# A change to a kernel

A Trainium2 kernel in Tile. Each change is traced through the code before it is run; then its result is given, and at the end why.

## The inputs

From the reference program:

~~~python
D_MODEL = 4096
BATCH = 1
SEQ = 256
DEPTH = 1
HEAD_DIM = 128
N_HEADS = D_MODEL // HEAD_DIM
N_HEADS_A = N_HEADS // 2
N_HEADS_B = N_HEADS - N_HEADS_A
D_A = N_HEADS_A * HEAD_DIM
D_B = N_HEADS_B * HEAD_DIM
D_MIX = D_A + D_B
DILATED_PATTERNS = ((128, 1), (512, 4), (2048, 16))
Q_BLOCK = 128
NSA_KV_HEADS = 2
NSA_GROUP = N_HEADS_B // NSA_KV_HEADS
D_KV_B = NSA_KV_HEADS * HEAD_DIM
CMP_BLOCK = 32
CMP_STRIDE = 16
CMP_HIDDEN = 2 * HEAD_DIM
SLC_BLOCK = 64
SLC_TOP = 16
SLC_LOCAL = 2
WIN_B = 512
NORM_EPS = 1e-6
kernel_name = 'hybrid_dilated_nsa_block'
_drawn_inputs = setup_inputs
def setup_inputs(seed: int = 0) -> dict:
    key = jax.random.key(seed)
    ks = jax.random.split(key, 14)
    d_in = sum(_in_widths())
    f = CMP_BLOCK * HEAD_DIM
    nrm = jax.random.normal
    return {
        'x': nrm(ks[0], (BATCH, SEQ, D_MODEL), jnp.float32),
        'norm_g': 1.0 + 0.02 * nrm(ks[1], (DEPTH, D_MODEL), jnp.float32),
        'w_in': nrm(ks[2], (DEPTH, D_MODEL, d_in), jnp.float32) * D_MODEL ** -0.5,
        'cmp_k_pe': 0.1 * nrm(ks[3], (DEPTH, CMP_BLOCK, HEAD_DIM), jnp.float32),
        'cmp_k_w1': nrm(ks[4], (DEPTH, f, CMP_HIDDEN), jnp.float32) * f ** -0.5,
        'cmp_k_w2': nrm(ks[5], (DEPTH, CMP_HIDDEN, HEAD_DIM), jnp.float32) * CMP_HIDDEN ** -0.5,
        'cmp_v_pe': 0.1 * nrm(ks[6], (DEPTH, CMP_BLOCK, HEAD_DIM), jnp.float32),
        'cmp_v_w1': nrm(ks[7], (DEPTH, f, CMP_HIDDEN), jnp.float32) * f ** -0.5,
        'cmp_v_w2': nrm(ks[8], (DEPTH, CMP_HIDDEN, HEAD_DIM), jnp.float32) * CMP_HIDDEN ** -0.5,
        'out_g_a': 1.0 + 0.02 * nrm(ks[9], (DEPTH, D_A), jnp.float32),
        'out_g_b': 1.0 + 0.02 * nrm(ks[10], (DEPTH, D_B), jnp.float32),
        'w_out': nrm(ks[11], (DEPTH, D_MIX, D_MODEL), jnp.float32) * D_MIX ** -0.5,
        'final_g': 1.0 + 0.02 * nrm(ks[12], (D_MODEL,), jnp.float32),
    }
def setup_inputs(seed=0):
    import zlib
    import numpy as np
    out = dict(_drawn_inputs(seed))
    spreads = {}
    factors = {'norm_g': 3.205,
     'cmp_k_pe': 8.0,
     'out_g_a': 30.867,
     'out_g_b': 32.096,
     'final_g': 8.297,
     'cmp_v_pe': 5.465}
    for name, (base, spread) in spreads.items():
        noise = np.random.default_rng([zlib.crc32(name.encode()), seed]).standard_normal(out[name].shape)
        drawn = base * np.exp(spread * noise) if base else spread * noise
        out[name] = jnp.asarray(drawn.astype(out[name].dtype))
    for name, factor in factors.items():
        out[name] = (out[name] * factor).astype(out[name].dtype)
    return out
~~~

## The kernel

This version passes the check below. Parts that the changes do not touch are left out, as marked.

~~~python
import math
from collections import deque
from contextlib import ExitStack
import numpy as np
import concourse.bass as bass
import concourse.tile as tile
from concourse import mybir
from concourse._compat import with_exitstack
F32 = mybir.dt.float32
F32R = mybir.dt.float32r
BF16 = mybir.dt.bfloat16
AF = mybir.ActivationFunctionType
OP = mybir.AluOpType
AX = mybir.AxisListType
P = 128
SEQ = 256
NT = SEQ // P
DM = 4096
KT = DM // P
HD = 128
NH = 16
DH = NH * HD
CW = 512
G4 = 4
NG = KT // G4
NCHUNK = 26
OUT_AT = [(i * CW, CW) for i in range(7)] + [(7 * CW, CW // 2), (7 * CW + CW // 2, CW // 2)]
W_KW = 22 * CW
W_GATE = 27 * CW
NGATE = 48
NC = 15
CST, CBL = 16, 32
Q = 32
HID = 256
EPS = 1e-6
WARM = 13
NKP = KT // 2
FAST = [1, 0, 1, 1, 0, 1, 1, 0, 1, 1, 0, 1, 0, 1, 0, 0]
FIRST = [0, 0, 1, 1, 0, 1, 1, 0, 1, 1, 0, 1, 0, 1, 0, 0]
SCALE = HD ** -0.5
BIG = 3.0e38
SLOPES = [float(np.exp2(np.float32(-8.0 * (h + 1) / NH))) for h in range(NH)]
SPAN = P + 2 * P
CP = 16
O_W, O_W0, O_C, O_S = 0, P, 2 * P, 2 * P + CP
N_B = O_S + 2 * P
N_B0 = 2 * P + CP
N_CONST = 2 * SPAN + N_B0 + N_B + P
def _constants():
    i = np.arange(P)[:, None]
    blocks = []
    for name in ("da", "mult"):
        for m in range(NT):
            d = (m * P + i) - np.arange((m + 1) * P)[None, :]
            c = ((d >= 0) & (d <= 128)) * 1.0
            c = c + ((d >= 0) & (d % 4 == 0)) + ((d >= 0) & (d % 16 == 0))
            blocks.append(np.where(c > 0, d, BIG) if name == "da" else c)
    keys = np.arange(P)
    ends = np.where(np.arange(CP) < NC, np.arange(CP) * CST + CBL - 1, 10 * SEQ)
    for m in range(NT):
        cols = [keys, ends, keys] if m == 0 else [P + keys, keys, ends, keys, P + keys]
        d = (m * P + i) - np.concatenate(cols)[None, :]
        blocks.append(np.where(d >= 0, d, BIG))
    blocks.append(np.eye(P))
    return np.concatenate(blocks, 1).astype(np.float32)
@with_exitstack
def hybrid_trunk(ctx: ExitStack, tc: tile.TileContext, a: dict):
    nc = tc.nc
    PS = bass.MemoryType.PSUM
    def opened(stack, name, bufs, **kw):
        return stack.enter_context(tc.tile_pool(name=name, bufs=bufs, reuse_waits="tile", **kw))
# ... lines 72 to 74 left out
    room = {}
    def mm3(out, lh, ll, rh, rl, start=True, stop=True):
        nc.tensor.matmul(out, lh, rh, start=start, stop=False)
        nc.tensor.matmul(out, lh, rl, start=False, stop=False)
        nc.tensor.matmul(out, ll, rh, start=False, stop=stop)
    def split_to(h, l, src, scale=None):
        if scale is None:
            nc.scalar.activation(h, src, AF.Copy)
            nc.vector.tensor_sub(l, src, h.bitcast(F32))
        else:
            nc.scalar.activation(h, src, AF.Copy, scale=scale)
            nc.vector.scalar_tensor_tensor(l, src, scale, h.bitcast(F32), op0=OP.mult, op1=OP.subtract)
    def rsqrt_mean(out, ss, width):
        t = room["work"].tile(list(out.shape), F32, name="rsq")
        nc.vector.tensor_scalar(t, ss, 1.0 / width, EPS, op0=OP.mult, op1=OP.add)
        nc.gpsimd.tensor_tensor(out, t, nhalf[:, : out.shape[1]], op=OP.pow)
    g_in = cst.tile([P, KT], F32, name="g_in")
    nhalf = cst.tile([P, 2], F32, name="nhalf")
    nc.vector.memset(nhalf, -0.5)
    ones = cst.tile([P, 1], F32, name="ones")
    nc.vector.memset(ones, 1.0)
    ident = cst.tile([P, P], F32, name="ident")
    g_out = cst.tile([P, KT], F32, name="g_out")
    K = {}
    QK = 8
    xh, xl = [], []
    x_raw = {}
    def load_xT(piece):
        q, half = divmod(piece, 2)
        if half == 0:
            xh.append(big.tile([P, QK, SEQ], F32R, name=f"xh{q}", tag="x", bufs=8))
            xl.append(big.tile([P, QK, SEQ], F32R, name=f"xl{q}", tag="x", bufs=8))
        t = x_raw[piece] = room["o"].tile([P, G4, SEQ], F32, name="xp", tag="o", bufs=8)
# ... lines 108 to 111 left out
                    nc.sync.dma_start(g_in, a["norm_g"])
        elif piece == 1:
            for j in range(0, G4, 2):
                nc.sync.dma_start(t[:, j : j + 2], a["xT"][piece, :, j : j + 2])
        else:
            nc.sync.dma_start(t, a["xT"][piece])
    def split_x(k):
        (q, i), (piece, j) = divmod(k, QK), divmod(k, G4)
        split_to(xh[q][:, i], xl[q][:, i], x_raw[piece][:, j], g_in[:, k : k + 1])
    x_nat = {}
    ssx = cst.tile([P, NT, 4], F32, name="ssx")
    def load_x_nat(i):
        m, q = divmod(i, 4)
        t = x_nat[i] = room["work"].tile([P, DM // 4], F32, name="xn", tag="xn", bufs=4)
        nc.sync.dma_start(t, a["x"][m * P : (m + 1) * P, q * DM // 4 : (q + 1) * DM // 4])
    def square_x(i):
        m, q = divmod(i, 4)
        t = x_nat.pop(i)
        nc.scalar.activation(t, t, AF.Square, accum_out=ssx[:, m, q : q + 1])
    rstd = cst.tile([P, NT], F32, name="rstd")
    def token_rms():
        s = room["work"].tile([P, NT], F32, name="ss")
        nc.vector.reduce_sum(s, ssx, axis=AX.X)
        rsqrt_mean(rstd, s, DM)
    sops = {}
    def add_blocks(s, a11, a12, a21, a22):
        nc.vector.scalar_tensor_tensor(s[:, 0], a21, -1.0, a22, op0=OP.mult, op1=OP.subtract)
        nc.vector.scalar_tensor_tensor(s[:, 1], s[:, 0], -1.0, a11, op0=OP.mult, op1=OP.subtract)
        nc.vector.tensor_tensor(s[:, 2], a11, a21, op=OP.subtract)
        nc.vector.tensor_tensor(s[:, 3], a12, s[:, 1], op=OP.subtract)
    minus_g = cst.tile([P, KT], F32, name="minus_g")
    def sum_blocks(i):
        if not FAST[i]:
            return
        k = 2 * i
        r1, r2 = x_raw[i // 2][:, k % G4], x_raw[i // 2][:, k % G4 + 1]
        a22 = room["work"].tile([P, P], F32, name="a22", tag="a22")
        nc.scalar.activation(a22, r2[:, P:], AF.Copy, scale=g_in[:, k + 1 : k + 2])
        s = sops[i] = room["work"].tile([P, 4, P], F32, name="st", tag="st")
        m1 = minus_g[:, k : k + 1]
        nc.vector.scalar_tensor_tensor(s[:, 0], r1[:, P:], m1, a22, op0=OP.mult, op1=OP.subtract)
        nc.vector.scalar_tensor_tensor(s[:, 1], r1[:, :P], m1, s[:, 0], op0=OP.mult, op1=OP.subtract)
        nc.vector.tensor_tensor(s[:, 2], a22, s[:, 1], op=OP.subtract)
        nc.vector.scalar_tensor_tensor(s[:, 3], r2[:, :P], g_in[:, k + 1 : k + 2], s[:, 1], op0=OP.mult, op1=OP.subtract)
    def split_sums(i):
        if FAST[i]:
            s = sops[i]
            t = room["sums"].tile([P, 2, 4, P], F32R, name=f"sum{i}")
            split_to(t[:, 0], t[:, 1], s)
            sops[i] = t
    def sums():
        nc.vector.tensor_scalar_mul(minus_g, g_in, -1.0)
        fast = [i for i in range(NKP) if FAST[i]]
        for n in range(len(fast) + 1):
            if n < len(fast):
                sum_blocks(fast[n])
            if n > 0:
                split_sums(fast[n - 1])
            yield
    tasks = deque()
    def advance():
        while tasks:
            t = tasks.popleft()
            try:
                next(t)
                tasks.appendleft(t)
                return
            except StopIteration:
                pass
    units = []
    chunks = []
    def add_chunk(srcs, width, lhs, done, before=None, pace=0.5):
        chunks.append((width, lhs, done, before, pace))
        n = KT // len(srcs)
        for g, src in enumerate(srcs):
            units.append((src, width, g * n, n, len(chunks) - 1))
    staged, splitted = {}, {}
    def stage_unit(u):
        src, width, k0, n, c = units[u]
        t = room["stage"].tile([P, n, width], F32, name="w", tag="w")
        if room["first"] and u == 0:
            for j, e in ((0, 1), (1, 2), (2, 4)):
                nc.scalar.dma_start(t[:, j:e], src[:, j:e])
        elif room["first"] and u < 4:
            for j in range(0, n, 2):
                nc.sync.dma_start(t[:, j : j + 2], src[:, j : j + 2])
        else:
            nc.sync.dma_start(t, src)
        staged[u] = t
    def split_unit(u, half):
# ... lines 202 to 204 left out
        h = room["split"].tile([P, n, width], F32R, name="wh", tag="wh")
        l = room["split"].tile([P, n, width], F32R, name="wl", tag="wl")
# ... lines 207 to 215 left out
    LOOK, LOOK_HELD = 2, 4
    def split_held(u, half, i):
        t = staged[u]
        n, width = 4, units[u][1]
        if i < 5:
            hl = room["held"].tile([P, 2, n, width], F32R, name="ehl", tag="ehl", bufs=5)
            h, l = hl[:, 0], hl[:, 1]
        else:
            h = room["split"].tile([P, n, width], F32R, name="eh", tag="wh")
            l = room["split"].tile([P, n, width], F32R, name="el", tag="wl")
        split_to(h, l, t[:, half * n : (half + 1) * n])
        splitted[u, half] = (h, l)
    hooks = {}
    def warm_up():
        idle = room["work"].tile([P, CW], BF16, name="idle", tag="st")
        nc.vector.memset(idle, 0.0)
        warm = room["psm"].tile([P, CW], F32, name="warm", tag="ps")
        for _ in range(WARM):
            nc.tensor.matmul(warm, idle[:, :P], idle, start=True, stop=True)
        first = room["work"].tile([P, 1], F32, name="first", bufs=1)
        nc.scalar.activation(first, ones, AF.Exp)
    def run_stream(begin=None, last=False, ordered=None):
        subs = [(u, s) for u in range(len(units)) for s in range(2)]
        n_st = n_sp = 0
        credit = 0.0
        ps = None
        first = room["first"]
        held_chunk = len(chunks) - 1 if last else None
        held = len(subs) - 8 if last else len(subs)
        for i, (u, s) in enumerate(subs):
            while True:
                if n_st < len(units) and n_st <= u + (2 if i else 0):
                    if first and n_st < 8:
                        load_xT(n_st)
# ... lines 250 to 256 left out
                    if first and n_st == 6:
                        early_loads()
                elif n_sp < len(subs) and n_sp <= i + (LOOK_HELD if n_sp >= held else LOOK) and subs[n_sp][0] < n_st:
                    if units[subs[n_sp][0]][4] == held_chunk:
                        if n_sp == len(subs) - 8:
                            open_held()
                        split_held(*subs[n_sp], n_sp - len(subs) + 8)
                    else:
                        split_unit(*subs[n_sp])
# ... lines 266 to 280 left out
            if k0 == 0 and s == 0:
                if before:
                    before()
                ps = [room["acc"].tile([P, CW], F32, name="acc", tag="acc") for _ in range(NT)]
            if c == held_chunk:
                wh, wl = splitted[u, s]
                for j in range(n):
                    h, l = lhs(k0 + n * s + j, 0)
                    mm3(ps[0][:, :width], h, l, wh[:, j], wl[:, j], start=(i == len(subs) - 8 and j == 0),
                        stop=(i == len(subs) - 1 and j == n - 1))
                for _ in range(2):
                    advance()
                continue
            wh, wl = splitted.pop((u, s))
            for j in range(n):
                k = k0 + n * s + j
                for m in range(NT):
                    h, l = lhs(k, m)
                    mm3(ps[m][:, :width], h, l, wh[:, j], wl[:, j], start=(k == 0), stop=(k == KT - 1))
                if k == KT - 1:
                    done(ps)
                if (c, k) in hooks:
                    hooks[c, k]()
                credit = min(credit + pace * width / CW, 2.0)
                while credit >= 1.0 and tasks:
                    credit -= 1.0
                    advance()
        if not last:
            return
        while tasks:
            advance()
        done(ps, 0)
        for i, (u, s) in enumerate(subs[-8:]):
            wh, wl = splitted.pop((u, s))
            k0, n = units[u][2:4]
            n //= 2
            for j in range(n):
                h, l = lhs(k0 + n * s + j, 1)
                mm3(ps[1][:, :width], h, l, wh[:, j], wl[:, j], start=(i == 0 and j == 0), stop=(i == 7 and j == n - 1))
        done(ps, 1)
    B12, B22, B11, B21 = range(4)
    T3, T1, T2, T4 = range(4)
    IN_PLACES, IN_BANKS = ("f0", "t", "w", "p", "f1"), ("p5", "p1", "p2", "p4", "p6", "p7", "p3", "e")
    OUT_PLACES, OUT_BANKS = ("f1", "t", "p", "f0", "w"), ("p7", "p1", "p6", "p5", "p4", "p2", "p3", "e")
    def run_pairs(w_src, dcs, lhs_of, sops, begin, places, names, out=False, later={}):
        fast, plain = [[i for i in range(NKP) if FAST[i] == f] for f in (1, 0)]
        plain.append(fast.pop())
        steps = [(0, (fast if f else plain).pop(0), f) for f in FIRST]
        steps += [(d, i, FAST[i]) for d in range(1, len(dcs)) for i in range(NKP)]
        N = len(steps)
        place, prev, used = [], [], {"f0": -3, "f1": -2, "p": -1}
        for n, (d, i, f) in enumerate(steps):
            x = "p" if not f and used["p"] <= n - 2 else min(("f0", "f1"), key=used.get)
            place.append(x)
            prev.append(used[x])
            used[x] = n
        LOADS = 3
        hl = {}
        for x in places:
            if x == "t":
                sums_b = room["pairs"].tile([P, 4, CW], F32, name="bt")
            elif x == "w":
                raw = [room["pairs"].tile([P, 4, CW], F32, name=f"bw{i}") for i in range(LOADS)]
            else:
                hl[x] = room["pairs"].tile([P, 2, 4 if x == "p" else 7, CW], F32R, name="b" + x)
        def load(n):
            if n < N:
                d, i, _ = steps[n]
                w, (g, half) = raw[n % LOADS], divmod(i, 2)
                ks = slice(2 * half, 2 * half + 2)
                c0, c1 = dcs[d][0]
                nc.sync.dma_start(w[:, B11 : B21 + 1], w_src[c0, g][:, ks])
                nc.sync.dma_start(w[:, B12 : B22 + 1], w_src[c1, g][:, ks])
        def split_blocks(n):
            w, t = raw[n % LOADS], sums_b
            h, l = hl[place[n]][:, 0], hl[place[n]][:, 1]
            if steps[n][2]:
                nc.scalar.activation(h[:, :3], w[:, B22:], AF.Copy)
                nc.vector.tensor_tensor(t[:, T3 : T1 + 1], w[:, B22 : B11 + 1],
                                        w[:, B12 : B12 + 1].to_broadcast([P, 2, CW]), op=OP.subtract)
                nc.scalar.activation(h[:, 3:5], t[:, T3 : T1 + 1], AF.Copy)
                nc.vector.tensor_add(t[:, T2], w[:, B22], t[:, T1])
                nc.vector.tensor_sub(t[:, T4], w[:, B21], t[:, T2])
                nc.scalar.activation(h[:, 5:], t[:, T2:], AF.Copy)
                nc.vector.tensor_sub(l[:, :3], w[:, B22:], h[:, :3].bitcast(F32))
                nc.vector.tensor_sub(l[:, 3:], t, h[:, 3:].bitcast(F32))
            else:
                split_to(h[:, :4], l[:, :4], w)
            load(n + LOADS)
        def block(i, row, col):
            return lhs_of(2 * i + col, row)
        def put_sums(d, ps, banks):
            dst = [scratch(dcs[d][1][c])[:, m] for c, m in ((0, 0), (1, 0), (0, 1), (1, 1))]
            for b in banks:
                t = room["parts"].tile([P, CW], F32, name="parts", tag="parts", bufs=8)
                nc.scalar.activation(t, ps[b], AF.Copy)
                for c in {"p1": (0, 1, 2, 3), "p5": (1, 3), "p6": (1, 2, 3), "p7": (2, 3),
                          "p2": (0,), "p3": (1,), "p4": (2,), "e": (3,)}[b]:
                    if b == "p1" and not out:
                        nc.gpsimd.dma_start(dst[c], t)
                    else:
                        nc.gpsimd.dma_start(dst[c], t, accum_op=OP.add)
        kept, resid = {}, {}
        def part():
            return room["parts"].tile([P, CW], F32, name="parts", tag="parts", bufs=8)
        def load_residual(d):
            for c, m in ((0, 0), (1, 0), (0, 1), (1, 1)):
                t = resid[f"c{m + 1}{c + 1}"] = part()
                c0 = dcs[d][0][c] * CW
                nc.gpsimd.dma_start(t, a["x"][m * P : (m + 1) * P, c0 : c0 + CW])
        def keep_first(ps):
            t = kept["c11"] = part()
            nc.scalar.activation(t, ps["p1"], AF.Copy)
            for x, y, bank in (("c12", "c11", "p6"), ("c21", "c12", "p7"), ("c22", "c21", "p5")):
                t = kept[x] = part()
                nc.vector.tensor_add(t, kept[y], ps[bank])
            nc.vector.tensor_add(kept["c12"], kept["c12"], ps["p5"])
            for x in resid:
                nc.vector.tensor_add(kept[x], kept[x], resid[x])
        def keep_rest(ps):
            for x, bank in (("c12", "p3"), ("c11", "p2"), ("c21", "p4"), ("c22", "e")):
                nc.vector.tensor_add(kept[x], kept[x], ps[bank])
            return kept
        split = 0
        def split_on(n):
            nonlocal split
            while split < N and split <= n + 3 and prev[split] <= n:
                split_blocks(split)
                split += 1
        for n in range(LOADS):
            load(n)
        for split in range(2):
            split_blocks(split)
        split = 2
        begin()
        split_on(-1)
        for n, (d, i, f) in enumerate(steps):
            if n % NKP == 0:
                ps = {b: room["banks"].tile([P, CW], F32, name=b) for b in names} if d == 0 else dict(ps)
                started = set()
            if out and d == len(dcs) - 1 and n % NKP == NKP // 2:
                load_residual(d)
            h, l = hl[place[n]][:, 0], hl[place[n]][:, 1]
            def product(bank, lhs, b, end=False):
                mm3(ps[bank], *lhs, h[:, b], l[:, b], start=bank not in started, stop=end)
                started.add(bank)
            if f:
                s = lambda j: (sops[i][:, 0, j], sops[i][:, 1, j])
                e = not any(k for _, _, k in steps[n + 1 : n - n % NKP + NKP])
                raws, sums = -B22, 3
                for bank, lhs, b in (
# ... lines 432 to 434 left out
                ):
                    product(bank, lhs, b, e and bank in ("p1", "p5", "p6", "p7"))
                if e and d == len(dcs) - 1:
                    keep_first(ps)
                elif e:
                    put_sums(d, ps, ("p1", "p7", "p5", "p6"))
            else:
                e = n % NKP == NKP - 1
                for bank, row, cols in (("p3", 0, (B12, B22)), ("p2", 0, (B11, B21)), ("p4", 1, (B11, B21)), ("e", 1, (B12, B22))):
                    for col, b in enumerate(cols):
                        product(bank, block(i, row, col), b, e and col == 1)
                if e and d == len(dcs) - 1:
                    return lambda: keep_rest(ps)
                if e:
                    put_sums(d, ps, ("p3", "p2", "p4", "e"))
# ... lines 450 to 452 left out
    def x_lhs(k, m):
        q, j = divmod(k, QK)
        return xh[q][:, j, m * P : (m + 1) * P], xl[q][:, j, m * P : (m + 1) * P]
    st = {}
    scr = {}
    def scratch(key, width=CW):
        if key not in scr:
            scr[key] = dram.tile([P, NT, width], F32, name=f"scr_{key}")
        return scr[key]
    def fetch(key, width=CW):
        t = room["zq"].tile([P, NT, width], F32, name="fetched", tag="qk", bufs=2)
        nc.sync.dma_start(t, scratch(key))
        return t
    def divide(t):
        for m in range(NT):
            nc.vector.tensor_scalar_mul(t[:, m], t[:, m], rstd[:, m : m + 1])
    def evict_away(key, width=CW):
        def done(ps):
            t = room["ev"].tile([P, NT, width], F32, name="away", tag="ev", bufs=3)
            for m in range(NT):
                nc.scalar.activation(t[:, m], ps[m][:, :width], AF.Copy, scale=rstd[:, m : m + 1])
            nc.sync.dma_start(scratch(key, width), t)
        return done
    def split_values(src):
        v = room["work"].tile([P, NT, 4, 2, HD], F32R, name="va", tag="n", bufs=2)
        for m in range(NT):
            split_to(v[:, m, :, 0], v[:, m, :, 1], src[:, m].rearrange("p (j d) -> p j d", j=4), rstd[:, m : m + 1])
        return v
    def transposed(src, key, scale=None):
        if key == "ka":
            hl = room["work"].tile([P, 2, 4, SEQ], F32R, name="kaT", tag="n", bufs=2)
            h, l = hl[:, 0], hl[:, 1]
        else:
            h = room["work"].tile([P, 4, SEQ], F32R, name=key + "Th", tag="qTh", bufs=1)
            l = room["work"].tile([P, 4, SEQ], F32R, name=key + "Tl", tag="qTl", bufs=1)
        for pair in range(2):
            pt = room["psm"].tile([P, 2, NT, P], F32, name="pt", tag="ps")
# ... lines 490 to 499 left out
    def o_tiles(which):
        if which not in o_sb:
            o_sb[which] = [room["o"].tile([P, NT, DH // 2], F32, name=f"o_{which}{q}", tag="o", bufs=4) for q in range(2)]
            o_sb["ss" + which] = cst.tile([P, NT, 4], F32, name="ss" + which)
        return o_sb[which]
    def o_at(which, c0, n):
        q, at = divmod(c0, DH // 2)
        return o_tiles(which)[q][:, :, at : at + n]
    def split_psum(pt, n, nm):
        h = room["work"].tile([P, CW], F32R, name=nm + "h", tag="pTh", bufs=2)
        l = room["work"].tile([P, CW], F32R, name=nm + "l", tag="pTl", bufs=2)
        split_to(h[:, :n], l[:, :n], pt[:, :n])
        return h, l
    def pipeline(units, stages, at):
        for t in range(len(units) + at[-1]):
            for f, d in reversed(list(zip(stages, at))):
                if 0 <= t - d < len(units):
                    f(units[t - d])
            yield
            yield
    def attend_a(hg):
        vsrc, qsrc = st.pop("va"), st.pop("qa")
        v = split_values(vsrc)
        ksrc = fetch(f"k{hg}")
# ... lines 524 to 537 left out
        o_tiles("a")
        parts = [slice(0, P), slice(P, SPAN)]
        live = {}
        def scores(j):
            s = room["psm"].tile([P, SPAN], F32, name="s", tag="ps")
            mm3(s[:, :P], qh[:, j, :P], ql[:, j, :P], kh[:, j, :P], kl[:, j, :P])
            mm3(s[:, P:], qh[:, j, P:], ql[:, j, P:], kh[:, j], kl[:, j])
            n = room["zq"].tile([P, SPAN], F32, name="n", tag="zt", bufs=4)
            nc.vector.scalar_tensor_tensor(n, K["DA"], SLOPES[hg * 4 + j], s, op0=OP.mult, op1=OP.subtract)
            mn = room["work"].tile([P, NT], F32, name="mn", tag="mn", bufs=4)
            den = room["work"].tile([P, NT], F32, name="den", tag="den", bufs=4)
            for m in range(NT):
                nc.vector.tensor_reduce(mn[:, m : m + 1], n[:, parts[m]], axis=AX.X, op=OP.min)
            for m in range(NT):
                nc.scalar.activation(n[:, parts[m]], n[:, parts[m]], AF.Exp, bias=mn[:, m : m + 1], scale=-1.0)
                nc.vector.scalar_tensor_tensor(n[:, parts[m]], n[:, parts[m]], 1.0, K["MULT"][:, parts[m]],
                                               op0=OP.mult, op1=OP.mult, accum_out=den[:, m : m + 1])
            rden = room["work"].tile([P, NT], F32, name="rden", tag="rden", bufs=4)
            nc.vector.reciprocal(rden, den)
            live[j] = (n, rden)
        def turn(j):
            n, rden = live[j]
            pt = room["psm"].tile([P, SPAN], F32, name="pt", tag="ps")
            for b in range(3):
                nc.tensor.transpose(pt[:, b * P : (b + 1) * P], n[:, b * P : (b + 1) * P], ident)
            live[j] = (*split_psum(pt, SPAN, "pa"), rden)
        def values(j):
            ph, pl, rden = live.pop(j)
            head = hg * 4 + j
            po = room["pso"].tile([P, NT, 2, HD], F32, name="po", tag="po")
# ... lines 568 to 573 left out
            t = room["work"].tile([P, NT, 2, HD], F32, name="ot", tag="c3", bufs=1)
# ... lines 575 to 579 left out
    def square_sums(which, hg):
        for m in range(NT):
            junk = room["zq"].tile([P, CW], F32, name="junk", tag="zt", bufs=4)
            nc.scalar.activation(junk, o_at(which, hg * CW, CW)[:, m], AF.Square,
                                 accum_out=o_sb["ss" + which][:, m, hg : hg + 1])
    def rms_of(which):
        s = room["work"].tile([P, NT], F32, name="so")
        nc.vector.reduce_sum(s, o_sb["ss" + which], axis=AX.X)
        r = cst.tile([P, NT], F32, name="ro" + which)
        rsqrt_mean(r, s, DH)
        o_sb["r" + which] = r
    yh, yl, turned = [None] * 4, [None] * 4, set()
    waiting, finished, gated = [("a", 0)], set(), set()
    def gate(which, i, sz):
        r = o_sb["r" + which]
        for m in range(NT):
            ys = o_at(which, i * CW, CW)[:, m]
            nc.vector.scalar_tensor_tensor(ys, ys, r[:, m : m + 1], sz[m], op0=OP.mult, op1=OP.mult)
        gated.add((which, i))
        yield
    def mixer_done(which):
# ... lines 601 to 605 left out
        def load():
            z = todo.pop(0)
            sz = [room["zq"].tile([P, CW], F32, name="sz", tag="zt", bufs=4) for m in range(NT)]
            for m in range(NT):
                nc.sync.dma_start(sz[m], scratch(f"z{z[0]}{z[1]}")[:, m])
            loaded.append((z, sz))
        load()
        if todo:
            load()
        for _ in range(3):
            yield
        while loaded:
            z, sz = loaded.popleft()
            for m in range(NT):
# ... lines 620 to 625 left out
    def gate_z(which, i):
        def done(ps):
            sz = [room["zq"].tile([P, CW], F32, name="sz", tag="zt", bufs=4) for m in range(NT)]
            last = which in finished and "b" in finished
            for m in range(NT):
                nc.scalar.activation(sz[m], ps[m], AF.Silu if last else AF.Copy, scale=rstd[:, m : m + 1])
            if last:
                tasks.appendleft(gate(which, i, sz))
            else:
                for m in range(NT):
                    nc.sync.dma_start(scratch(f"z{which}{i}")[:, m], sz[m])
                waiting.append((which, i))
        return done
    def turn_y(which, f0):
        q, j0 = divmod(f0 + (NH if which == "b" else 0), QK)
        if yh[q] is None:
            yh[q] = big.tile([P, QK, SEQ], F32R, name=f"yh{q}", tag="x", bufs=8)
            yl[q] = big.tile([P, QK, SEQ], F32R, name=f"yl{q}", tag="x", bufs=8)
        pt = room["psm"].tile([P, 2, NT, P], F32, name="pt", tag="ps")
        n = [o_at(which, (f0 + j) * P, P) for j in range(2)]
        for j in range(2):
            for m in range(NT):
                nc.tensor.transpose(pt[:, j, m], n[j][:, m], ident)
        k = q * QK + j0
        for j in range(2):
            nc.scalar.activation(n[j], pt[:, j], AF.Copy, scale=g_out[:, k + j : k + j + 1])
        n = o_at(which, f0 * P, 2 * P).rearrange("p m (j t) -> p j m t", j=2)
        h, l = [x[q][:, j0 : j0 + 2].rearrange("p j (m t) -> p j m t", m=NT) for x in (yh, yl)]
        split_to(h, l, n)
        turned.update((k, k + 1))
        yield
    y_sops = {}
    def sum_y(which, f0):
        i = (f0 + (NH if which == "b" else 0)) // 2
        if FAST[i]:
            n = o_at(which, f0 * P, 2 * P)
            s = room["res0"].tile([P, 4, P], F32, name="st", tag="st", bufs=2)
            add_blocks(s, n[:, 0, :P], n[:, 0, P:], n[:, 1, :P], n[:, 1, P:])
            yield
            t = y_sops[i] = room["sums"].tile([P, 2, 4, P], F32R, name=f"ysum{i}")
            split_to(t[:, 0], t[:, 1], s)
        yield
    B = {}
    def open_b():
        B["gates"] = room["work"].tile([P, NT, NGATE], F32, name="gates", bufs=1)
        B["kch"] = room["work"].tile([P, 2, CP], F32R, name="kch", bufs=1)
        B["kcl"] = room["work"].tile([P, 2, CP], F32R, name="kcl", bufs=1)
        B["vc3"] = room["work"].tile([3 * Q, 2, HD], F32R, name="vc3", bufs=1)
    w1, small = {}, {}
    def load_w1(i):
        if i < 8:
            w1[i] = room["o"].tile([P, 2 * 4, HID], F32, name="w1", tag="o", bufs=4)
            nc.sync.dma_start(w1[i], a[f"cmp_{'kv'[i // 4]}_w1"][i % 4])
    def load_small(which):
        pe = room["work"].tile([P, CBL], F32, name="pe", tag="pe", bufs=2)
        nc.sync.dma_start(pe, a[f"cmp_{'kv'[which]}_pe"])
        w2 = room["zq"].tile([P, 2, HD], F32, name="w2", tag="zt", bufs=4)
        nc.sync.dma_start(w2, a[f"cmp_{'kv'[which]}_w2"])
        small[which] = pe, w2
    def compress(t, which):
        tT = room["zq"].tile([P, 2, NT, P], F32, name="cT", tag="zt", bufs=4)
        pt = room["psm"].tile([P, 2, NT, P], F32, name="pt", tag="ps")
        for g in range(2):
            for m in range(NT):
                c0 = which * 2 * HD + g * HD
                nc.tensor.transpose(pt[:, g, m], t[:, m, c0 : c0 + HD], ident)
        nc.scalar.activation(tT, pt, AF.Copy)
        if which == 1:
            st["va"], st["qa"] = fetch("v0"), fetch("q0")
        pe, w2 = small.pop(which)
        w2h = room["work"].tile([P, 2, HD], F32R, name="w2h", tag="pTh", bufs=2)
        w2l = room["work"].tile([P, 2, HD], F32R, name="w2l", tag="pTl", bufs=2)
        yield
        bhl = room["o"].tile([P, CBL, 2, 2, NC], F32R, name="bhl", tag="o", bufs=4)
        bt = room["work"].tile([P, CBL, 2, NC], F32, name="bt", tag="qTh", bufs=1)
# ... lines 701 to 708 left out
        ph = room["pso"].tile([4 * NC, 2, HID], F32, name="ph", tag="po")
        ready = {}
        for grp in range(9):
            if grp < 8:
                w = room["work"].tile([P, 2, 4, HID], F32R, name="w1hl", tag="n", bufs=2)
# ... lines 714 to 720 left out
            if grp > 0:
                w = ready.pop(grp - 1)
                for j in range(4):
                    l = (grp - 1) * 4 + j
# ... lines 725 to 727 left out
        halves = room["work"].tile([4 * NC, HID], F32, name="halves", tag="pTh", bufs=2)
# ... lines 729 to 731 left out
        pt = room["psm"].tile([P, 2, 2, 2 * NC], F32, name="pt", tag="ps")
# ... lines 733 to 735 left out
        x = room["work"].tile([P, 2, 2 * NC], F32, name="gx", tag="gx", bufs=1)
        u = room["work"].tile([P, 2, 2 * NC], F32, name="gu", tag="gu", bufs=1)
# ... lines 738 to 745 left out
        hh = room["work"].tile([P, 2, 2 * NC], F32R, name="hh", tag="hh", bufs=1)
        hl = room["work"].tile([P, 2, 2 * NC], F32R, name="hl", tag="hl", bufs=1)
# ... lines 748 to 751 left out
        if which == 0:
            pk = room["psm"].tile([P, 2, NC], F32, name="pk", tag="ps")
# ... lines 754 to 756 left out
            kc = room["work"].tile([P, 2, CP], F32, name="kc", tag="kc", bufs=1)
# ... lines 758 to 760 left out
        else:
            for g in range(2):
                wide = room["zq"].tile([P, 2, 3, Q], F32, name="wide", tag="zt", bufs=4)
# ... lines 764 to 766 left out
                rh = room["work"].tile([P, 2, 3 * Q], F32R, name="rh", tag="pTh", bufs=2)
                rl = room["work"].tile([P, 2, 3 * Q], F32R, name="rl", tag="pTl", bufs=2)
                split_to(rh, rl, wide.rearrange("p f i c -> p f (i c)"))
                pv = room["psm"].tile([3 * Q, HD], F32, name="pv", tag="ps")
# ... lines 771 to 775 left out
    def start_b():
        for s in "hl":
            st["kT" + s] = room["kv"].tile([P, 2, N_B], F32R, name="kT" + s, tag="kT" + s)
        v = room["kv"].tile([P, 2, NT, 2, 2 * HD], F32R, name="vB", tag="v")
# ... lines 780 to 782 left out
        def put_k(br, t):
            pt = room["psm"].tile([P, 2, NT, P], F32, name="pt", tag="ps")
            for g in range(2):
                for m in range(NT):
                    nc.tensor.transpose(pt[:, g, m if br == 0 else 1 - m], t[:, m, g * HD : (g + 1) * HD], ident)
            at = O_S if br == 0 else O_W
            split_to(st["kTh"][:, :, at : at + SEQ], st["kTl"][:, :, at : at + SEQ],
                     pt.rearrange("p g m t -> p g (m t)"))
        def put_v(br, t):
            split_to(st["vBh"][:, :, br], st["vBl"][:, :, br], t)
        sel, kw = st.pop("sel"), st.pop("kw")
        put_k(1, kw)
        divide(sel)
# ... lines 796 to 808 left out
    def attend_b(hg):
        for _ in range(0 if hg else 3):
            yield
        qb = st.pop("qb")
        divide(qb)
        yield
# ... lines 815 to 827 left out
    def attend_half(hg, m):
# ... lines 829 to 835 left out
        n = room["work"].tile([P, 4, N_B + CP], F32, name="nb", tag="n", bufs=2)
# ... lines 837 to 840 left out
        den = room["work"].tile([P, 4, 2], F32, name="den", tag="den", bufs=4)
        live = {}
        def scores(j):
            for a0, a1 in cuts:
                s = room["psm"].tile([P, a1 - a0], F32, name="s", tag="ps")
                mm3(s, qh[:, j, ms], ql[:, j, ms], kh[:, g, a0:a1], kl[:, g, a0:a1])
                nc.vector.scalar_tensor_tensor(n[:, j, a0:a1], K["DB"][m][:, a0 - lo : a1 - lo], SLOPES[hg * 4 + j], s,
                                               op0=OP.mult, op1=OP.subtract)
            mn = room["work"].tile([P, 2], F32, name="mn", tag="mn", bufs=4)
            nc.vector.tensor_reduce(mn, both[:, j], axis=AX.X, op=OP.min)
            for i, sec in enumerate(sections):
                nc.scalar.activation(n[:, j, sec], n[:, j, sec], AF.Exp, bias=mn[:, 1 - i : 2 - i], scale=-1.0,
                                     accum_out=den[:, j, i : i + 1])
        def shares(j):
            nc.vector.reciprocal(den[:, j : j + 2], den[:, j : j + 2])
            nc.vector.tensor_mul(den[:, j : j + 2], den[:, j : j + 2], gt[:, j : j + 2, 1:3])
        def weigh(j):
            for i, sec in enumerate(sections):
                nc.vector.tensor_scalar_mul(n[:, j, sec], n[:, j, sec], den[:, j, i : i + 1])
        def compressed():
            c = n[:, :, O_C:O_S]
            mc = room["work"].tile([P, 4], F32, name="mc", tag="mc", bufs=2)
            dc = room["work"].tile([P, 4], F32, name="dc", tag="dc", bufs=2)
# ... lines 864 to 872 left out
            c3 = live["c"] = room["work"].tile([P, 4, 3, Q], F32, name="c3", tag="c3", bufs=1)
# ... lines 874 to 880 left out
        def turn(i):
            at, rows, _, vl = blocks[i]
            pt = room["psm"].tile([P, 4, P], F32, name="pt", tag="ps")
# ... lines 884 to 889 left out
            h = room["work"].tile([P, CW], F32R, name="pbh", tag="pTh", bufs=2)
# ... lines 891 to 895 left out
            else:
                l = room["work"].tile([P, CW], F32R, name="pbl", tag="pTl", bufs=2)
                split_to(h, l, flat)
                live["p", i] = (h, l)
        def values(i):
            if i == 0:
                live["o"] = room["pso"].tile([P, CW], F32, name="po", tag="po")
            _, _, vh, vl = blocks[i]
            ph, pl = live.pop(("p", i))
            if vl is None:
                nc.tensor.matmul(live["o"], vh, ph, start=False, stop=False)
            else:
                mm3(live["o"], vh, vl, ph, pl, start=i == 0, stop=i == len(blocks) - 1)
        for j in range(5):
            if j < 4:
# ... lines 911 to 918 left out
            yield
        for i in range(len(blocks) + 1):
            if i < len(blocks):
                turn(i)
            if i > 0:
                values(i - 1)
            yield
        oT = room["zq"].tile([P, 4, P], F32, name="oT", tag="zt", bufs=4)
        nc.scalar.activation(oT.rearrange("p j t -> p (j t)"), live["o"], AF.Copy)
        yield
        pt = room["psm"].tile([P, 4, P], F32, name="pt", tag="ps")
# ... lines 930 to 933 left out
        junk = room["zq"].tile([P, CW], F32, name="junk", tag="zt", bufs=4)
        nc.scalar.activation(junk, flat, AF.Square, accum_out=ss[:, m, hg : hg + 1])
        yield
    def y_lhs(k, m):
        while k not in turned:
            advance()
        q, j = divmod(k, QK)
        return yh[q][:, j, m * P : (m + 1) * P], yl[q][:, j, m * P : (m + 1) * P]
    res = {}
    NOUT = 9
    ssr = cst.tile([P, NT, NOUT], F32, name="ssr")
    def load_x(pool, i):
        c0, width = OUT_AT[i]
        xr = room[pool].tile([P, NT, width], F32, name="xr", tag="xr", bufs=1 if i == 0 else 2)
        nc.gpsimd.dma_start(xr, a["x"][:, c0 : c0 + width].rearrange("(m p) c -> p m c", p=P))
        return xr
    def load_gf(pool, width):
        gf = room[pool].tile([P, width], F32, name="gf", bufs=1)
        src = a["final_g"]
        nc.gpsimd.dma_start(gf, bass.AP(tensor=src.tensor, offset=src.offset, ap=[[0, P], [1, width]]))
        return gf
    def square_r(pool, r, m, i):
        junk = room[pool].tile([P, r.shape[-1]], F32, name="junk", tag="junk", bufs=1 if i == 0 else 2)
        nc.scalar.activation(junk, r, AF.Square, scale=DM ** -0.5, accum_out=ssr[:, m, i : i + 1])
    def res_at(i, m):
        c0, width = OUT_AT[i]
        q, at = divmod(c0, DM // 2)
        if (q, m) not in res:
            res[q, m] = room["o"].tile([P, DM // 2], F32, name=f"r{q}{m}", tag="o", bufs=4)
        return res[q, m][:, at : at + width]
    def first_chunk(xr, gf):
        for m in range(NT):
            r = xr[:, m]
            square_r("res0", r, m, 0)
            nc.vector.tensor_mul(r, r, gf)
        nc.gpsimd.dma_start(scratch("r0"), xr)
    def gf_at(i):
        c0, width = OUT_AT[i]
        return res["gf"][:, c0 : c0 + width]
    taken = set()
    def fetch_chunk(i):
        for m in range(NT):
            nc.gpsimd.dma_start(res_at(i, m), scratch(f"r{i}")[:, m])
        yield
    def take_chunk(i, kept=None):
        for m in range(NT):
            r = res_at(i, m)
            src = r if kept is None else kept[m]
            square_r("zq", src, m, i)
            nc.vector.tensor_mul(r, src, gf_at(i))
            taken.add((i, m))
            yield
    def out_chunk(i):
        def before():
            res["in", i] = load_x("zq", i)
        def done(ps, only=None):
            xr, gf = res["in", i], gf_at(i)
            for m in range(NT) if only is None else [only]:
# ... lines 992 to 996 left out
                else:
                    mean = room["work"].tile([P, 1], F32, name="mean")
# ... lines 999 to 1001 left out
                    finish(m, r, gf, mean)
        return before, done
    def finish(m, last, gf, mean):
        junk = room["zq"].tile([P, last.shape[-1]], F32, name="junk", tag="junk", bufs=2)
        ss = room["work"].tile([P, 1], F32, name="sr")
        nc.vector.scalar_tensor_tensor(junk, last, 1.0 / DM, last, op0=OP.mult, op1=OP.mult, accum_out=ss)
        t = room["work"].tile([P, 1], F32, name="rsq")
        nc.vector.tensor_add(t, ss, mean)
        r = cst.tile([P, 1], F32, name=f"rout{m}")
# ... lines 1011 to 1028 left out
    def w_chunk(col):
        return [a["w_in"][col, g] for g in range(NG)]
    def early_loads():
        nc.sync.dma_start(ident, a["consts"][:, N_CONST - P :])
        nc.sync.dma_start(g_out, a["out_g"])
    def next_stage():
        units.clear()
        chunks.clear()
        hooks.clear()
        staged.clear()
        splitted.clear()
    def banks(acc, psm, pso):
        stack = ExitStack()
        for name, n in (("acc", acc), ("psm", psm), ("pso", pso)):
            room[name] = opened(stack, name, n, space=PS)
        return stack
    right = ExitStack()
    room["ev"] = opened(right, "ev", 1, side="right")
# ... lines 1047 to 1050 left out
        room[name] = opened(inner, name, n)
    room["apart"].tile([P, 3 * HID], F32, name="apart")
# ... lines 1053 to 1055 left out
    add_chunk(w_chunk(20), CW, x_lhs, first_ps.extend, pace=0.4)
    add_chunk([a["w_kw"][g] for g in range(4)], 2 * HD, x_lhs, evict_away("kw", 2 * HD), pace=0.8)
    add_chunk([a["w_vg"][g] for g in range(8)], 2 * HD + NGATE, x_lhs, last_ps.extend, pace=0.8)
    hooks[0, 14] = lambda: tasks.append(sums())
    hooks[1, 26] = token_rms
    hooks[1, 28] = lambda: evict_away("kvc")(first_ps)
    run_stream()
    while tasks:
        advance()
    inner.close()
    room["pairs"] = opened(inner, "pairs", 1)
    def begin_pairs():
        evict_away("vg", 2 * HD + NGATE)(last_ps)
        psum.close()
        room["banks"] = opened(psum, "banks", 1, space=PS)
        right.close()
        room["parts"] = opened(right, "parts", 1, side="right")
    dcs = []
    for i in (0, 2):
        for n, c in (("q", 0), ("k", 4), ("v", 8)):
            dcs.append(((c + i, c + i + 1), (f"{n}{i}", f"{n}{i + 1}")))
        dcs.append(((16 + i, 17 + i), (f"qb{i}", f"qb{i + 1}")))
    dcs.append(((21, 12), ("sel", "za0")))
    ordered = ExitStack()
    ordered.enter_context(tc.manual_schedule())
    def put_residual(c):
        nc.gpsimd.dma_start(scratch(f"r{c}"), a["x"][:, c * CW : (c + 1) * CW].rearrange("(m p) c -> p m c", p=P))
# ... lines 1083 to 1090 left out
        room[name] = opened(mid, name, n)
    for name, n in (("zq", 2), ("work", 2)):
        room[name] = opened(top, name, n)
    def begin_rest():
# ... lines 1095 to 1102 left out
        cmat = room["work"].tile([P, N_CONST - P], F32, name="cmat", bufs=1)
# ... lines 1104 to 1106 left out
    def load_first():
        st["kvc"] = fetch("kvc")
        load_small(0)
        load_w1(0)
        load_w1(1)
    def attentions():
        t = st.pop("kvc")
        tasks.extend([compress(t, 0), compress(t, 1)] + [attend_a(hg) for hg in range(4)] + [mixer_done("a"), start_b()]
                     + [attend_b(hg) for hg in range(4)] + [mixer_done("b")])
# ... lines 1116 to 1119 left out
    for which, c, i in z_chunks:
        add_chunk(w_chunk(c + i), CW, x_lhs, gate_z(which, i), pace=1.5 if chunks else 1.1)
    n_in = len(chunks)
    hooks[n_in - 1, 8] = lambda: tasks.extend(turn_y("a", f) for f in range(0, 8, 2))
    hooks[n_in - 1, 16] = lambda: tasks.extend(turn_y("a", f) for f in range(8, 16, 2))
# ... lines 1125 to 1129 left out
    def before_out():
        while len(gated) < 8:
            advance()
        top.close()
        right.close()
        room["sums"] = opened(right, "ysums", 1, side="right")
        room["res0"] = opened(right2, "res0", 1, side="right")
        room["in0"] = load_x("res0", 0), load_gf("res0", CW)
    first_out = []
    add_chunk([a["w_out"][0, g] for g in range(NG)], CW, y_lhs, first_out.extend, before_out, pace=1.3)
    run_stream(begin_rest, ordered=ordered)
    while tasks:
        advance()
    mid.close()
    room["pairs"] = opened(inner, "pairs", 1)
    def begin_out():
        for m in range(NT):
            t = room["res0"].tile([P, CW], F32, name="st", tag="st", bufs=2)
            nc.scalar.activation(t, first_out[m], AF.Copy)
            first_out[m] = t
        psum.close()
        room["banks"] = opened(psum, "banks", 1, space=PS)
    def store_first():
        for m in range(NT):
            r = room["in0"][0][:, m]
            nc.vector.tensor_add(r, first_out[m], r)
        first_chunk(*room["in0"])
        right2.close()
        room["parts"] = opened(right2, "parts", 1, side="right")
    ordered.enter_context(tc.manual_schedule())
    rest = run_pairs(a["w_out"], dcs, y_lhs, y_sops, begin_out, OUT_PLACES, OUT_BANKS, out=True, later={9: store_first})
# ... lines 1161 to 1163 left out
        room[name] = opened(ctx, name, n)
    def begin_last():
        kept = rest()
        psum.close()
        room["acc"] = opened(ctx, "acc", 4, space=PS)
        res["gf"] = load_gf("zq", DM)
        tasks.extend([
            fetch_chunk(0), fetch_chunk(1), fetch_chunk(2), take_chunk(5, [kept["c11"], kept["c21"]]),
            take_chunk(6, [kept["c12"], kept["c22"]]), fetch_chunk(3), take_chunk(1), fetch_chunk(4),
            take_chunk(2), take_chunk(3), take_chunk(4),
        ])
    def open_held():
        while not {(5, 0), (5, 1), (6, 0), (6, 1)} <= taken:
            advance()
        right2.close()
        right.close()
        room["held"] = opened(ctx, "held", 1)
        room["work"] = opened(ctx, "work", 2)
    for i in (7, 8):
        before, done = out_chunk(i)
# ... lines 1184 to 1186 left out
def _tiles(w, n):
    return w.reshape(NG, G4, P, n, CW).transpose(3, 0, 2, 1, 4)
def kernel(x, norm_g, w_in, cmp_k_pe, cmp_k_w1, cmp_k_w2, cmp_v_pe, cmp_v_w1, cmp_v_w2,
           out_g_a, out_g_b, w_out, final_g):
# ... lines 1191 to 1215 left out
    for name, arr in arrays.items():
        arr = np.ascontiguousarray(arr)
        feeds[f"in_{name}"] = arr
        aps[name] = nc.dram_tensor(f"in_{name}", arr.shape, mybir.dt.from_np(arr.dtype), kind="ExternalInput").ap()
    aps["out"] = nc.dram_tensor("out", (SEQ, DM), F32, kind="ExternalOutput").ap()
    with tile.TileContext(nc) as tc:
        hybrid_trunk(tc, aps)
    r = run_bass_kernel_spmd(nc, [feeds], core_ids=[0])
    return r.results[0]["out"].reshape(1, SEQ, DM)
~~~

## The check

Each version is built for the chip and then run in the instruction-level simulator with its race detector on. The run must end, and the outputs must be finite and agree with the reference within bounds. A version can fail by a data race, a semaphore race, a deadlock, NaN or inf, wrong values, a read of memory that it has not written, or a refusal by the build. The simulator fills memory that was never written with NaN and refuses most reads of bytes that still belong to an earlier tile. Tile gives a tile its slot at its first write; tiles of one tag take their slots in the order in which the code first writes them, while other ready work may be reordered; a deadlock over slots is found when the kernel is built. The race detector takes semaphore waits and drains, with what follows from them, as order. Queue order serves between TensorE's matmuls and transposes, except in the row-tile case below; on another engine it does not order a compute instruction's write after an earlier compute instruction's read, whatever the distance. It also counts as data races, when nothing orders them, two engines on one PSUM bank and 32-partition quadrant, reads included; two matmuls from different row tiles of one tiling mode into one bank and quadrant; and two Pool instructions in which different Q7 cores both read or both write the same 16 partitions, the cores being counted from each operand's start partition. A wait on an engine's compute instruction covers its earlier compute instructions. Most reads of SBUF or PSUM bytes last written under another tensor's name are refused, padding included.

## Change 1, to the kernel above

~~~diff
--- before.py
+++ after.py
@@ -35,7 +35,8 @@
 EPS = 1e-6
 WARM = 13
 NKP = KT // 2
-FAST = [1, 0, 1, 1, 0, 1, 1, 0, 1, 1, 0, 1, 0, 1, 0, 0]
+FAST_IN = [1, 0, 1, 1, 0, 1, 1, 0, 1, 1, 0, 1, 1, 0, 1, 0]
+FAST_OUT = [1, 0, 1, 1, 0, 1, 1, 0, 1, 1, 0, 1, 0, 1, 0, 0]
 FIRST = [0, 0, 1, 1, 0, 1, 1, 0, 1, 1, 0, 1, 0, 1, 0, 0]
 SCALE = HD ** -0.5
 BIG = 3.0e38
@@ -141,7 +142,7 @@
         nc.vector.tensor_tensor(s[:, 3], a12, s[:, 1], op=OP.subtract)
     minus_g = cst.tile([P, KT], F32, name="minus_g")
     def sum_blocks(i):
-        if not FAST[i]:
+        if not FAST_IN[i]:
             return
         k = 2 * i
         r1, r2 = x_raw[i // 2][:, k % G4], x_raw[i // 2][:, k % G4 + 1]
@@ -154,14 +155,14 @@
         nc.vector.tensor_tensor(s[:, 2], a22, s[:, 1], op=OP.subtract)
         nc.vector.scalar_tensor_tensor(s[:, 3], r2[:, :P], g_in[:, k + 1 : k + 2], s[:, 1], op0=OP.mult, op1=OP.subtract)
     def split_sums(i):
-        if FAST[i]:
+        if FAST_IN[i]:
             s = sops[i]
             t = room["sums"].tile([P, 2, 4, P], F32R, name=f"sum{i}")
             split_to(t[:, 0], t[:, 1], s)
             sops[i] = t
     def sums():
         nc.vector.tensor_scalar_mul(minus_g, g_in, -1.0)
-        fast = [i for i in range(NKP) if FAST[i]]
+        fast = [i for i in range(NKP) if FAST_IN[i]]
         for n in range(len(fast) + 1):
             if n < len(fast):
                 sum_blocks(fast[n])
@@ -323,8 +324,10 @@
     IN_PLACES, IN_BANKS = ("f0", "t", "w", "p", "f1"), ("p5", "p1", "p2", "p4", "p6", "p7", "p3", "e")
     OUT_PLACES, OUT_BANKS = ("f1", "t", "p", "f0", "w"), ("p7", "p1", "p6", "p5", "p4", "p2", "p3", "e")
     def run_pairs(w_src, dcs, lhs_of, sops, begin, places, names, out=False, later={}):
+        FAST = FAST_OUT if out else FAST_IN
         fast, plain = [[i for i in range(NKP) if FAST[i] == f] for f in (1, 0)]
-        plain.append(fast.pop())
+        while len(fast) > sum(FIRST):
+            plain.append(fast.pop())
         steps = [(0, (fast if f else plain).pop(0), f) for f in FIRST]
         steps += [(d, i, FAST[i]) for d in range(1, len(dcs)) for i in range(NKP)]
         N = len(steps)
@@ -372,7 +375,7 @@
         def put_sums(d, ps, banks):
             dst = [scratch(dcs[d][1][c])[:, m] for c, m in ((0, 0), (1, 0), (0, 1), (1, 1))]
             for b in banks:
-                t = room["parts"].tile([P, CW], F32, name="parts", tag="parts", bufs=8)
+                t = room["parts"].tile([P, CW], F32, name="parts", tag="parts", bufs=6)
                 nc.scalar.activation(t, ps[b], AF.Copy)
                 for c in {"p1": (0, 1, 2, 3), "p5": (1, 3), "p6": (1, 2, 3), "p7": (2, 3),
                           "p2": (0,), "p3": (1,), "p4": (2,), "e": (3,)}[b]:
@@ -382,7 +385,7 @@
                         nc.gpsimd.dma_start(dst[c], t, accum_op=OP.add)
         kept, resid = {}, {}
         def part():
-            return room["parts"].tile([P, CW], F32, name="parts", tag="parts", bufs=8)
+            return room["parts"].tile([P, CW], F32, name="parts", tag="parts", bufs=6)
         def load_residual(d):
             for c, m in ((0, 0), (1, 0), (0, 1), (1, 1)):
                 t = resid[f"c{m + 1}{c + 1}"] = part()
@@ -657,7 +660,7 @@
     y_sops = {}
     def sum_y(which, f0):
         i = (f0 + (NH if which == "b" else 0)) // 2
-        if FAST[i]:
+        if FAST_OUT[i]:
             n = o_at(which, f0 * P, 2 * P)
             s = room["res0"].tile([P, 4, P], F32, name="st", tag="st", bufs=2)
             add_blocks(s, n[:, 0, :P], n[:, 0, P:], n[:, 1, :P], n[:, 1, P:])
~~~

### Trace

1. Hunks in order.
- `FAST` becomes `FAST_IN` (ones at 0, 2, 3, 5, 6, 8, 9, 11, 12, 14: ten) and `FAST_OUT` (the old list, nine ones).
- `sum_blocks`, `split_sums`, `sums`: use `FAST_IN`; touch tags "a22", "st", tiles `sum{i}` in `room["sums"]`, and `x_raw`.
- `run_pairs`: a local `FAST`; a `while` loop trims `fast` to `sum(FIRST)`; touches `steps`, `place`, `prev`.
- `put_sums` and `part`: tag "parts" goes from `bufs=8` to `bufs=6`.
- `sum_y`: uses `FAST_OUT`, the same values as before.

2. Counts for the first pair of chunks. `FIRST` has ones at 2, 3, 5, 6, 8, 9, 11, 13: eight ones, eight zeros. Input call: `fast` has ten entries and `plain` is [1, 4, 7, 10, 13, 15]. The loop pops 14, then 12, so `fast` is [0, 2, 3, 5, 6, 8, 9, 11] and `plain` is [1, 4, 7, 10, 13, 15, 14, 12]. Eight and eight match `FIRST`, and all sixteen i appear once. Pairs 14 and 12 run by `block(i, row, col)` from `xh`, `xl`, which hold every k. Output call: nine entries, one pop (13), identical to the old `plain.append(fast.pop())`.

3. Do the new fast pairs have operands? For d ≥ 1, i = 12 and 14 read `sops[i]`. `sums` walks the `FAST_IN` list, so `sum_blocks(12)` reads `x_raw[6][:, 0]`, `[:, 1]` (k = 24) and `sum_blocks(14)` reads `x_raw[7][:, 0]`, `[:, 1]` (k = 28). Both pieces are loaded by `load_xT` for `n_st < 8`, into tag "o" with `bufs=8`. `split_sums` writes `sum12` and `sum14` before `run_pairs`, since `while tasks: advance()` drains the generator. Pair 13 turns plain and needs no sum. Tag "st" keeps the same lag of one between write and split.

4. The end flags for d ≥ 1 of the input call. The last fast step is n % 16 = 14, where `e` is true as step 15 is plain; step 15 is the last plain step and `e = n % NKP == NKP - 1` holds. So `put_sums(d, ps, ("p1", "p7", "p5", "p6"))` still precedes `put_sums(d, ps, ("p3", "p2", "p4", "e"))`, and "p1" with the plain `dma_start` still comes first. `started` gives `start=True` to the first product in each bank. The placement loop and `split_on` depend only on the `f` sequence: steps 11, 12 take the two f places, 13 takes "p", 14 an f place, 15 "p" (used at 13 ≤ 15 − 2). Each split waits for `prev[split] <= n`; the call of `split_on` in the loop is in lines left out.

5. Space. One more `sum{i}` tile: 2 × 4 × 128 × 4 = 4096 bytes per partition. "parts" drops two slots of 512 × 4 = 2048 bytes, 4096 in all. The pool openings are partly left out, so no total can be formed; during the pairs the two cancel, and before `begin_pairs` the growth is 4 KiB.

6. "parts" in `put_sums`. Each trip allocates one tile, written by `nc.scalar.activation(t, ps[b], AF.Copy)` and read only by its own `nc.gpsimd.dma_start` lines. No reader needs a later tile, so six slots rotate: tile 7 waits for the DMAs of tile 1, which need nothing newer. This closes.

7. "parts" in the last d of the input call. `out` is false, so `load_residual` is not called and `resid` is empty. `keep_first` takes four tiles: c11, c12, c21, c22. Four live tiles fit six slots, the earlier `put_sums` tiles being released by their DMAs.

8. "parts" in the last d of the output call. `if out and d == len(dcs) - 1 and n % NKP == NKP // 2: load_residual(d)` fires at step 8 and writes four `part()` tiles by DMA: R11, R12, R21, R22, slots 1 to 4. By then `store_first` (`later={9: store_first}`) has reopened `room["parts"]`; the output `dcs` is built in lines left out, but `begin_last` shows chunks 1 to 4 fetched from scratch and 5, 6 taken from `kept`, so the last d comes well after step 9. At step 13, the last fast one of `FAST_OUT`, `keep_first(ps)` runs:
- `kept["c11"] = part()`, written from `ps["p1"]`: slot 5.
- c12 = c11 + `ps["p6"]`: slot 6.
- c21 = c12 + `ps["p7"]`: a seventh tile.
- c22 = c21 + `ps["p5"]`: an eighth tile.
- `tensor_add(kept["c12"], kept["c12"], ps["p5"])`.
- `for x in resid: nc.vector.tensor_add(kept[x], kept[x], resid[x])`, in the order c11, c12, c21, c22.
Four plus four is the old `bufs=8`, which agrees with the constant that was removed.

9. Can the seventh tile get a slot from six? c11 and c12 stay live until `keep_rest` and `take_chunk`, so only a residual tile can free one. R21 and R22 are read only by adds into c21 and c22, which need those tiles first. R11 is read only by `kept["c11"] += R11`; that add overwrites c11, whose earlier reader is the write of c12, and c12 has slot 6. So the add has no dependency on c21, and if ready work is reordered, R11 is released and c21 takes its slot. That removes the first suspicion under reordering and sends the question on to c22.

10. The eighth tile, even with reordering. After c21 is written, live tiles are R12, R21, R22, c11, c12, c21. R12 is released by `kept["c12"] += R12`, which follows `kept["c12"] += ps["p5"]`. That one overwrites c12 after its read by the write of c21, which is done, and it reads `ps["p5"]`, as does the write of c22, which is traced ahead of it. So R12 could be released ahead of c22, and give it a slot, only if these two reads of `ps["p5"]` may change places. The outcome therefore turns on whether these VectorE instructions may leave code order.

11. Order in this region. The line before the call is `ordered.enter_context(tc.manual_schedule())`, then `rest = run_pairs(a["w_out"], ..., out=True, ...)`, and `keep_first` is traced inside that call. The Trainium skill does not say what `manual_schedule` does; its name and place point to instructions kept in written order. The Trainium skill's "PSUM — Partial Sum Buffer" states that the VectorE queue is strict FIFO. In written order the write of c21 stands on VectorE ahead of every add that reads a residual tile: it waits for a slot, the slot waits for `kept["c11"] += R11`, and that add is queued behind it on the same engine. That is a cycle.

12. Remaining places. `sum_y` and `y_sops` are unchanged in value. No new operand type or engine appears. A use of module-level `FAST` elsewhere would lie in lines left out; the printed lines show none.

13. Weighing. The index changes of steps 2 to 4 close. The space growth of step 5 is small and offset in the pairs phase, so a refusal for space is possible but not shown. The slot shortage of steps 8 to 11 needs eight "parts" tiles in code order against six slots; it escapes only if the adds of step 9 and 10 are moved ahead, which the manual schedule around the call is expected to prevent. The forecast is a deadlock over slots of tag "parts" at the write of `kept["c21"]`, found when the kernel is built.

Verdict before the run: it deadlocks (chance of passing: 13 in 100).

### Result

The version deadlocked.

~~~text
DeadlockException: Deadlock detected!
Tile parts_12082 (needed by I-12083, InstTensorTensor from kernel.py::399) is waiting for a slot of tag 'parts' (without tag= or offset=, a tile's tag is its name) of pool 'parts' (bufs=6); all of that tag's slots are held by parts_11912, parts_11914, parts_11916, parts_11918, parts_12078, parts_12080.
Tile wh_12214 (needed by I-12216, InstActivation from kernel.py::83) is waiting for a slot of tag 'wh' (without tag= or offset=, a tile's tag is its name) of pool 'split' (bufs=3); all of that tag's slots are held by wh_12154, wh_12158, wh_12164.
Tile w_12248 (needed by I-12249, InstDMACopy from kernel.py::200) is waiting for a slot of tag 'w' (without tag= or offset=, a tile's tag is its name) of pool 'stage' (bufs=3); all of that tag's slots are held by w_12152, w_12162, w_12168.
If the tiles on a line above must be live at the same time, raise bufs= for their tag or give some of them another tag.
  line 1224, in kernel: with tile.TileContext(nc) as tc:
~~~

## Trying a fix

Steps 8 and 11 found it: parts_11912 to parts_11918 are the residuals, parts_12078 and parts_12080 are c11 and c12, and parts_12082 is c21. The output call needs eight slots in its reopened pool; only the input call gains `sum{i}`, so six belong there alone.

~~~diff
--- before.py
+++ after.py
@@ -376,5 +376,5 @@
             dst = [scratch(dcs[d][1][c])[:, m] for c, m in ((0, 0), (1, 0), (0, 1), (1, 1))]
             for b in banks:
-                t = room["parts"].tile([P, CW], F32, name="parts", tag="parts", bufs=6)
+                t = room["parts"].tile([P, CW], F32, name="parts", tag="parts", bufs=8 if out else 6)
                 nc.scalar.activation(t, ps[b], AF.Copy)
                 for c in {"p1": (0, 1, 2, 3), "p5": (1, 3), "p6": (1, 2, 3), "p7": (2, 3),
@@ -386,5 +386,5 @@
         kept, resid = {}, {}
         def part():
-            return room["parts"].tile([P, CW], F32, name="parts", tag="parts", bufs=6)
+            return room["parts"].tile([P, CW], F32, name="parts", tag="parts", bufs=8 if out else 6)
         def load_residual(d):
             for c, m in ((0, 0), (1, 0), (0, 1), (1, 1)):
~~~

Four residual and four kept tiles fit eight slots, so c21 and c22 no longer wait for adds queued behind them. The output call has the pool size and nine sums of the passing kernel. The input call keeps six slots, enough for its four kept tiles, which offset the tenth sum. The remaining risks are the 4 KiB of growth before `begin_pairs`, a refusal or race hidden by the deadlock, and rounding from the added fast pair; all seem small. Chance of passing: 85 in 100.

The patched version passed the check.

The run confirms that eight slots in the output call end the deadlock and that six serve the input call; the patched version was not run on a chip. The patch cures the fault and keeps the tenth fast pair. It gives up the smaller "parts" tag in the output call, where no extra sum tile asks for the room. The two hunks passed together; neither was tested alone.

## Why change 1 failed

The deciding rule stands in the message: tiles that must be live at the same time need as many slots of their tag. In the order of the code, four residual and four kept tiles are live together. `bufs=8` protected these lines before the change. The build took no add early to free a slot; the enclosing `tc.manual_schedule()` likely holds the written order, though no version without it was run.

On a chip. The build stops while the instructions are being ordered, so no program exists and nothing reaches a chip.

The trace in hindsight. Steps 8 and 11 decide the case, and the result bears them out. Step 11 guessed the effect of `tc.manual_schedule()`. The result shows that the reordering weighed in steps 9 and 10 did not happen, though the message does not name the reason. Steps 4, 5, 8 and 12 rested on left-out lines: the `split_on` call, the pool openings, the output `dcs` and other uses of `FAST`. The patched version keeps `FAST_IN`, the extra sum tile and six slots for the input call, so the index and space doubts were not faults there.

To carry over. When `bufs` is lowered on a tag, count for each call of the function the most tiles of that tag that are live at once in code order, each from its first write to its last reader. Fewer slots can serve only where the build may move a last reader ahead of the write that waits. Include branches such as `out=True` that preload extra tiles.
